# A change to a kernel

A Trainium2 kernel in raw Bass. Each change is traced through the code before it is run; then its result is given, and at the end why.

## The inputs

From the reference program:

~~~python
D_MODEL = 1024
BATCH = 1
SEQ = 256
DEPTH = 1
PLE_DIM = 256
EPS = 1e-6
ROPE_THETA = 10000.0
MOBA_HEADS = 8
MOBA_HEAD_DIM = 64
MOBA_BLOCK = 256
MOBA_TOPK = 3
MOBA_Q_CHUNK = 16
MOBA_WIDTH = MOBA_HEADS * MOBA_HEAD_DIM
MLA_HEADS = 8
MLA_Q_LORA = 256
MLA_KV_LORA = 128
MLA_NOPE_DIM = 64
MLA_ROPE_DIM = 32
MLA_V_DIM = 64
MLA_QK_DIM = MLA_NOPE_DIM + MLA_ROPE_DIM
MLA_WIDTH = MLA_HEADS * MLA_V_DIM
MLA_Q_BLOCK = 128
N_EXPERTS = 32
TOP_K = 4
D_EXPERT = 1024
SWIGLU_LIMIT = 7.0
SWIGLU_ALPHA = 1.702
EXPERT_ROW_BLOCK = 128
IN_SPLITS = (MOBA_WIDTH, MOBA_WIDTH, MOBA_WIDTH, MLA_Q_LORA, MLA_KV_LORA, MLA_ROPE_DIM, D_MODEL, D_MODEL)
D_IN = 3 * MOBA_WIDTH + MLA_Q_LORA + MLA_KV_LORA + MLA_ROPE_DIM + 2 * D_MODEL
CHUNK = 64
N_MEM = 256
MEM_HEADS = 4
MEM_HEAD_DIM = D_MODEL // MEM_HEADS
MIX_WIDTH = D_MODEL
HG_WIDTH = MIX_WIDTH // 2
HG_HEADS = 4
HG_HEAD_DIM = HG_WIDTH // HG_HEADS
SB_WIDTH = MIX_WIDTH - HG_WIDTH
SB_HEADS = 8
SB_BLOCK = 128
D_FF = 2816
def setup_inputs(seed=0):
    out = dict(first_inputs(seed))
    for name, value in second_inputs(seed + 1).items():
        if name != "x":
            out[name + "_2"] = value
    return out
def setup_inputs(seed=0):
    import zlib
    import numpy as np
    out = dict(_drawn_inputs(seed))
    spreads = {}
    factors = {'moba_q_norm': 3.197,
     'moba_k_norm': 4.007,
     'mla_q_lat_norm': 8.0,
     'mla_kv_lat_norm': 4.194,
     'mla_q_norm': 3.175,
     'mla_k_norm': 4.929,
     'b_gate_up': 8.0,
     'b_down': 8.0,
     'g_ple': 8.0,
     'ffn1_norm_2': 7.203,
     'mix_norm_2': 3.469,
     'hg_gnorm_2': 8.0,
     'sb_gnorm_2': 29.698,
     'mem_q_norm_2': 8.0,
     'mem_kv_norm_2': 8.0,
     'ffn2_norm_2': 22.838}
    for name, (base, spread) in spreads.items():
        noise = np.random.default_rng([zlib.crc32(name.encode()), seed]).standard_normal(out[name].shape)
        drawn = base * np.exp(spread * noise) if base else spread * noise
        out[name] = __import__('jax').numpy.asarray(drawn.astype(out[name].dtype))
    for name, factor in factors.items():
        out[name] = (out[name] * factor).astype(out[name].dtype)
    return out
~~~

## The kernel

This version passes the check below. Parts that the changes do not touch are left out, as marked.

~~~python
from contextlib import ExitStack
from typing import NamedTuple
import numpy as np
import concourse.bass as bass
from concourse import mybir
F32 = mybir.dt.float32
F32R = mybir.dt.float32r
BF16 = mybir.dt.bfloat16
I32 = mybir.dt.int32
ALU = mybir.AluOpType
ACT = mybir.ActivationFunctionType
AXX = mybir.AxisListType.X
S, D, EPS = 256, 1024, 1e-6
# ... lines 14 to 28 left out
    for half, cc, cs in ((32, C_RC, C_RS), (16, C_MC, C_MS)):
# ... lines 30 to 73 left out
class Plan:
    def __init__(self):
        self.parts, self.of = [], {}
        add = self.add
# ... lines 78 to 91 left out
        for e in range(NE + 1):
# ... lines 93 to 98 left out
            if e:
                add(("down", e - 1), [("w_down", 4 * k, 4, 0, 1024) for k in range(2)], e - 1, False)
# ... lines 101 to 110 left out
        for x, c0 in (("hv", 1024), ("hg", 1536)):
            add(x, [("w_in_2", 4 * i, 4, c0, 512) for i in range(2)])
# ... lines 113 to 118 left out
        self.ffn("ffn2")
        self.place()
    def add(self, key, parts, expert=-1, split=True):
        self.of[key] = [len(self.parts) + i for i in range(len(parts))]
        self.parts += [Part(name, expert, k0, k, c0, n, split) for name, k0, k, c0, n in parts]
    def ffn(self, f):
        for b in range(DFF // 256):
            for i, x in enumerate(("gate", "up")):
                self.add((f, x, b), [(f + "_w_gu_2", 0, 8, i * DFF + b * 256, 256)])
        for k in range(DFF // 256):
            self.add((f, "down", k), [(f + "_w_down_2", 2 * k, 2, 0, 1024)])
# ... lines 130 to 134 left out
    def place(self):
        first, crowded, behind = (self.of[k][0] for k in (("gate_up", 0), ("gate_up", CHECK), ("ple_gate", 0)))
        self.apart, self.aside = self.of["gate_up", 0][3], self.of["down", 0][0]
# ... lines 138 to 141 left out
        while i < len(self.parts):
# ... lines 143 to 156 left out
            for k, s in enumerate(slots):
# ... lines 158 to 167 left out
class Chunks:
    def __init__(self, chunks):
        self.chunks = chunks
    def __getitem__(self, at):
        p, k, cols = at
        return self.chunks[k][p, cols]
class Count:
    def __init__(self, name, sem, known):
        self.name, self.sem, self.known, self.new = name, sem, known, {}
        self.last = None
    def stage(self, name):
        self.at, self.n = self.sem(f"{self.name}_{name}_done"), 0
    def now(self, *keys):
        self.n += 1
        for k in keys:
            assert k not in self.new, k
            self.new[k] = (self.at, self.n)
        self.last = self.at, self.n
        return self.at, 1
# ... lines 187 to 197 left out
def build(nc, d, out, known):
    plan = Plan()
    parts, of = plan.parts, plan.of
    with ExitStack() as ctx:
# ... lines 202 to 207 left out
        def place(name, n, *types):
            o = at[0]
            at[0] += -(-4 * n // 64) * 64
            return [nc.alloc_sbuf_tensor_at(f"{name}{i}", [128, n * 2 if t == BF16 else n], t, offset=o)
                    for i, t in enumerate(types)]
# ... lines 213 to 215 left out
        (x_t,) = place("xres", 2 * D, F32)
# ... lines 217 to 228 left out
        PS = ctx.enter_context(nc.psum_tensor("PS", [128, 8, 512], F32))
# ... lines 230 to 237 left out
        def W(o, *shape):
            return view(Wt, o, shape)
# ... lines 240 to 255 left out
        def rows(w, k0, nk, c0, n):
            return w[k0 * 128:(k0 + nk) * 128, c0:c0 + n].rearrange("(k p) n -> p k n", p=128)
        stat_at = [0]
        def stats(n):
            o = stat_at[0]
            stat_at[0] += n
            assert stat_at[0] <= 640
            return stat[:, o:o + n]
# ... lines 264 to 271 left out
        def raw_chunk(i, kk):
            if i == plan.apart:
                return (W(6144, 2048), W(10240, 2048))[kk]
            return chunks(raw(i), i)[:, kk, :]
        def down_half(i, kk, dh):
            if i == plan.aside:
                return aside[kk][dh]
            return chunks(raw(i), i)[:, kk, dh * 512:(dh + 1) * 512]
        def hi(i):
            return held(ring_r, i, SLOT // 2)
        def lo(i):
            return held(ring_r, i, 0)
        aside = [[v[:, 0:512], v[:, 512:1024]] for v in (cst[:, C_HM:C_HM + 1024], W(12288, 1024), W(14336, 1024))]
        aside.append([more_t[:, 0:512], W(21632, 512)])
        def chunks(v, i):
            return v.rearrange("p (k n) -> p k n", k=parts[i].k)
        pe, act, dve, pool = (Count(n, sem, known.get(n)) for n in ("pe", "act", "dve", "pool"))
        def ready(i):
            if not parts[i].split:
                return in_memory(i)
            return (dve if plan.on_vector(i) else pool)["lo", i]
        (x_in0, x_in1, id_in, colv_in, rowv_in, tables_in, hm_in, bgu_in, bd_in, wr_in, p_in, mem_in, final_in, out_done) = (
# ... lines 294 to 299 left out
        tail = of["down", NE - 1][1]
# ... lines 301 to 307 left out
        xs = W(12096, 2, D)
        rx = stats(2)
# ... lines 310 to 332 left out
        ss_a, ss_l, ss_b = stats(32), stats(4), stats(32)
        ss_q, ss_k = ss_b[:, 0:16], ss_b[:, 16:32]
        mx_s, sm_s = {n: stats(16) for n in ("moba", "mla")}, {n: stats(16) for n in ("moba", "mla")}
        rq = stats(16)
        table_out, tables_out = stats(1), stats(12)
        SUMS = {n: stats(4) for n in ("out", "after", "ple", "mix", "mem", "ffn2", "final")}
        ss_of = {n: stats(2) for n in ("out", "after", "mem_s", "ple", "mix", "mem", "ffn2", "final")}
        hT32 = W(18240, 8, 256)
        hnl, hnh, rn = R32(0, 2, D), R32(2048, 2, D), ss_of["out"]
# ... lines 342 to 356 left out
        m8, nmx, sm_r = W(R0 + 400, 2, 8), stats(2), stats(2)
# ... lines 358 to 360 left out
        cs = stats(2)
# ... lines 362 to 375 left out
        normed = W(0, 2, D)
        KT, VM = 19968, 17920
        kT, vm = W(KT, 8, 256), W(VM, 2, 1024)
        mem, mem_sq = W(14336, D), W(KT, D)
# ... lines 380 to 384 left out
        hT = (R32(6144, 22, 256), R32(6144 + 5632, 22, 256))
# ... lines 386 to 407 left out
        lb, om, mxx, eb = stats(4), stats(4), stats(4), stats(4)
        ss_hg, ss_sb = stats(8), stats(16)
# ... lines 410 to 414 left out
        mixed = W(2048, 2, D)
        SBS = 64 ** -0.5
# ... lines 417 to 423 left out
        def pair(bp):
            return PS[:, bp:bp + 2, :].rearrange("p b (j t) -> p (b j) t", j=4)
        def hm(n):
            return bc(C(C_HM + n * 128, 128), [128, 8, 128], 1)
        def sb_bank(g):
            return 6 if g % 2 else 2
        def sb_views(g):
            return (W(768 * (g % 2), 2, 384), W(15360 + 768 * (g % 2), 2, 384),
                    PS[:, sb_bank(g):sb_bank(g) + 2, 0:384])
        m_qT, m_P, m_PT = W(10240, 8, 256), W(12288, 8, 256), W(14336, 2, 4, 256)
        oT = (R32(4096, 8, 256), R32(6144, 8, 256))
# ... lines 435 to 440 stand in the diff
        def moba_k(h, k0, k1):
            return qkTa[(h % 2) * 64:(h % 2) * 64 + 64, 4 + h // 2, k0:k1]
        def mla_q(h, q):
            return qkT[0:96, h, q * 128:(q + 1) * 128]
        def mla_k(h, k0, k1):
            return qkT[0:96, 8 + h, k0:k1]
        def tensor(e):
            def idle_products(bank, n):
                for _ in range(n):
                    e.matmul(PS[:, bank, :], notb[:, :], bc(notb[:, :], [128, 4, 128], 1), start=True, stop=True,
                             skip_group_check=True)
            def turn_pair(src, c0, m, bank, key):
                for c in range(m):
                    for h in range(2):
                        o = PS[:, bank, c * 256 + h * 128:c * 256 + h * 128 + 128]
                        t = e.transpose(o, src[:, h, (c0 + c) * 128:(c0 + c + 1) * 128], ident)
                t.then_inc(*pe.now(key))
            def tok(lT, of_w, h, o, key, chunk=None, nk=8):
                kper = nk // len(of_w)
                hs = slice(h * 128, (h + 1) * 128)
                for k in range(nk):
                    i, kk = of_w[k // kper], k % kper
                    if h == 0 and kk == 0:
                        e.wait_ge(*ready(i))
                    if chunk is not None and k % 2 == 0:
                        e.wait_ge(*dve[chunk, k // 2])
                    whi, wlo = chunks(hi(i), i), chunks(lo(i), i)
# ... lines 468 to 471 left out
            def tok_part(lT, of_w, part, h, o, key, waits=()):
                i, hs = of_w[part], slice(h * 128, (h + 1) * 128)
                nk = parts[i].k
                if h == 0 and i > 1:
                    e.wait_ge(*ready(i))
                whi, wlo = chunks(hi(i), i), chunks(lo(i), i)
                for kk in range(nk):
# ... lines 479 to 481 left out
                    if h == 0 and i in (0, 1):
                        e.wait_ge(*dve["lo", i, kk])
# ... lines 484 to 488 left out
            def feat(rT, i, bank, key, chunk=None):
                e.wait_ge(*ready(i))
                whi, wlo = chunks(hi(i), i), chunks(lo(i), i)
# ... lines 492 to 500 left out
            def feat_halves(rT, i, bank, key, chunk=None):
                e.wait_ge(*ready(i))
                whi, wlo = chunks(hi(i), i), chunks(lo(i), i)
# ... lines 504 to 521 left out
            def tok_both(lT, i, bank, key):
                e.wait_ge(*ready(i))
                whi, wlo = chunks(hi(i), i), chunks(lo(i), i)
# ... lines 525 to 532 left out
            def small(lT, nk, i, n0, n, h, o, key, last):
                e.wait_ge(*ready(i))
                w = chunks(raw(i), i)
# ... lines 536 to 539 left out
            def half_feat(rT, i, bank, kh, key, chunk=None):
                if kh == 0:
                    e.wait_ge(*ready(i))
                whi, wlo = chunks(hi(i), i), chunks(lo(i), i)
# ... lines 544 to 553 left out
            def into(name, base, key, rT, two, last, rsb):
# ... lines 555 to 572 left out
                for h in range(2):
                    t = e.matmul(PS[:, rsb, h * 128:(h + 1) * 128], ss_of[name][:, h:h + 1].to_broadcast([128, 128]), ident,
# ... lines 575 to 612 left out
            for h, x_in in enumerate((x_in0, x_in1)):
# ... lines 614 to 720 left out
            def logits(k):
                e.wait_ge(*(dve if k // 2 % 2 else act)["hT", k // 2, k % 2])
# ... lines 723 to 738 left out
            def biases(n):
                one_e = selb[0:96, n:n + 1].to_broadcast([96, 64])
                for bank, c0 in ((bank_g(n), 0), (bank_u(n), DE)):
                    for hf in range(2):
                        e.matmul(PS[hf * 64:hf * 64 + 64, bank, :], one_e, bgub[0:96, c0 + hf * 512:c0 + hf * 512 + 512],
                                 start=True, stop=False, skip_group_check=True)
            for i in range(4):
                e.wait_ge(*(dve if i % 2 else act)["hT", i, 1])
# ... lines 747 to 759 left out
            def gather(g, i, bank):
                for c in range(2):
                    for h in range(2):
                        if c == 0:
                            e.wait_ge(*dve["PG", g, h])
                        for z, half in enumerate((hnh, hnl)):
                            t = e.matmul(PS[:, bank, c * 256:(c + 1) * 256], half[:, h, 256 * i + c:256 * i + 256:2],
# ... lines 767 to 790 left out
            def gate_up(n):
# ... lines 792 to 800 left out
                for kp in range(4):
                    if n == 0 and kp < 3:
                        e.wait_ge(*dve["hnl", 1, min(kp + 1, 2)])
# ... lines 804 to 812 left out
                    e.wait_ge(*ready(w))
                    if i == 0:
                        e.wait_ge(*dve["XG", g, kp])
# ... lines 816 to 822 left out
                    t.then_inc(*pe.now(("w", w), *([("gu", n)] if kp == 3 else [])))
# ... lines 824 to 848 left out
            def down(n):
                for kp in range(2):
# ... lines 851 to 853 left out
                    if w != tail:
                        e.wait_ge(*ready(w))
                    for kk in range(4):
                        if w == tail:
                            e.wait_ge(*((tail_in[kk], 16) if kk < 3 else ready(w)))
                        for dh in range(2):
                            t = e.matmul(PS[dh * 64:dh * 64 + 64, BDN, :], HT[:, kk, kp * 64:kp * 64 + 64],
                                         down_half(w, kk, dh), start=kp == 0 and kk == 0,
                                         stop=kp == 1 and kk == 3, skip_group_check=True)
                    t.then_inc(*pe.now(("w", w), *([("dn", n)] if kp == 1 else [])))
            def combine(n):
                e.wait_ge(*dve["YR", n])
                for half in (YRh, YRl):
                    for h in range(2):
                        for dh in range(2):
                            p0 = dh * 64
                            t = e.matmul(PS[:, BY + 2 * h + dh, :], PW[n % 2][p0:p0 + 64, h * 128:(h + 1) * 128],
                                         half[p0:p0 + 64, :], start=False, stop=False, skip_group_check=True)
                t.then_inc(*pe.now(("comb", n)))
            def combine_last():
# ... lines 874 to 876 left out
                for dh in range(2):
                    for h in range(2):
                        p0 = dh * 64
                        for half in (YRh, YRl):
                            t = e.matmul(PS[:, BY + 2 * h + dh, :], PW[n % 2][p0:p0 + 64, h * 128:(h + 1) * 128],
                                         half[p0:p0 + 64, :], start=False, stop=half is YRl, skip_group_check=True)
# ... lines 883 to 906 left out
            def crowded():
# ... lines 908 to 912 left out
                with e.If(most > CAP):
                    for c in range(8):
                        for h in range(2):
                            o = PS[:, 4 + c // 2, (c % 2) * 256 + h * 128:(c % 2) * 256 + h * 128 + 128]
                            for half in (hnh, hnl):
                                m = e.matmul(o, half[:, h, c * 128:(c + 1) * 128].bitcast(F32), ident, start=half is hnh,
                                             stop=half is hnl, skip_group_check=True)
# ... lines 920 to 929 left out
            for n in range(NE):
# ... lines 931 to 943 left out
                if n:
# ... lines 945 to 948 left out
                    down(n - 1)
# ... lines 950 to 966 left out
            down(NE - 1)
# ... lines 968 to 986 left out
            def ffn(f, xT):
                for blk in range(1, 11):
                    for x in ("gate", "up"):
                        if blk == 1 and x == "up":
                            e.wait_ge(*dve[f + "N", 3])
                        if blk == 2 and x == "up":
                            e.wait_ge(*act[f, "silu", 0])
                            e.wait_ge(*dve[f, "hT", 0])
                        if blk > 2:
                            e.wait_ge(*(act[f, "silu", blk - 2] if x == "gate" else dve[f, "hT", blk - 2]))
                        feat_halves(xT, of[f, x, blk][0], ffn_bank(x, blk), (f, x, blk),
                                    f + "N" if blk == 1 and x == "gate" else None)
                e.wait_ge(*dve[f, "hT", 9])
                e.wait_ge(*act[f, "silu", 10])
                for kp in range(9):
                    w = of[f, "down", kp][0]
                    e.wait_ge(*ready(w))
                    e.wait_ge(*dve[f, "hT", kp])
                    for kk, h in ((0, 0), (0, 1), (1, 0), (1, 1)):
                        c, hs = 2 * kp + kk, slice(h * 128, (h + 1) * 128)
                        for q, (z, half) in enumerate(((0, hi(w)), (0, lo(w)), (1, hi(w)))):
                            for nb in range(2):
                                t = e.matmul(PS[:, 4 + 2 * h + nb, :], hT[z][:, c, hs],
                                             chunks(half, w)[:, kk, nb * 512:(nb + 1) * 512], start=c == 0 and q == 0,
                                             stop=False, skip_group_check=True)
                    t.then_inc(*pe.now(("w", w)))
            def ffn_last(f, h, nb, end=False):
                hs = slice(h * 128, (h + 1) * 128)
                for kp in (9, 10):
                    w = of[f, "down", kp][0]
                    if h + nb == 0:
                        e.wait_ge(*ready(w))
                        e.wait_ge(*dve[f, "hT", kp])
                    for kk in range(2):
                        for z, half in ((0, hi(w)), (0, lo(w)), (1, hi(w))):
                            t = e.matmul(PS[:, 4 + 2 * h + nb, :], hT[z][:, 2 * kp + kk, hs],
                                         chunks(half, w)[:, kk, nb * 512:(nb + 1) * 512], start=False,
                                         stop=kp == 10 and kk == 1 and z == 1, skip_group_check=True)
                    if end and kp == 9:
                        t.then_inc(*pe.now(("w", w)))
                t.then_inc(*pe.now((f, "down", h, nb), *([("w", w)] if end else [])))
            def ffn_two(f):
                return [(of[f, x, 0][0], i, (f, x, 0)) for i, x in enumerate(("gate", "up"))]
# ... lines 1030 to 1032 left out
            for nb, h in ((0, 0), (0, 1), (1, 0)):
                ffn_last("ffn1", h, nb)
            into("mix", 0, "mixT", mix_xT, [(of["qf", 2 + c][0], 4 + c, ("qf", 2 + c)) for c in range(2)],
                 lambda: ffn_last("ffn1", 1, 1, True), 7)
# ... lines 1037 to 1139 left out
            def out_product(kh, nb, h):
                w = of["out2", kh][nb]
                if h == 0:
                    e.wait_ge(*ready(w))
                hs, o = slice(h * 128, (h + 1) * 128), PS[:, 4 + 2 * nb + h, :]
                for kk in range(4):
# ... lines 1146 to 1148 left out
                    whi, wlo = chunks(hi(w), w), chunks(lo(w), w)
# ... lines 1150 to 1197 left out
            mem_values(0)
            mem_turn(2)
            mem_values(1)
            mem_turn(3)
            mem_values(2)
            mem_values(3)
            def mem_out(b, h):
                tok(oT, of["mem_o", b], h, PS[:, 2 * b + h, :], ("mem_o", b, h), "oT" if b + h == 0 else None)
            for b, h in ((0, 0), (0, 1), (1, 0)):
                mem_out(b, h)
            into("ffn2", 4, "ffn2T", xT, ffn_two("ffn2"), lambda: mem_out(1, 1), 2)
# ... lines 1209 to 1216 stand in the diff
                while made[0] <= i:
                    j = made[0]
                    made[0] += 1
                    if parts[j].split:
                        e.wait_ge(*in_memory(j))
                        e.copy(hi(j), raw(j)).then_inc(*act.now(("hi", j)))
            def turned(dst, i, bank, name, from_t, key):
                e.wait_ge(*pe[from_t])
                for c in range(2):
                    t = e.activation(dst[0][:, 2 * i + c, :], PS[:, bank, c * 256:(c + 1) * 256], ACT.Identity,
                                     scale=gain(name, 2 * i + c))
                    t.then_inc(*act.now((key, i, c)))
            def squares(name, h, nb, junk=None):
                e.wait_ge(*dve["x_" + name, h, nb])
                e.activation((normed if junk is None else junk)[:, h, nb * 512:(nb + 1) * 512], x[:, h, nb * 512:(nb + 1) * 512], ACT.Square,
                             accum_out=SUMS[name][:, 2 * h + nb:2 * h + nb + 1]).then_inc(*act.now(("sq_" + name, h, nb)))
            def root(name, h, ss):
                e.wait_ge(*dve["ms_" + name, h])
                e.activation(ss[:, h:h + 1], ss[:, h:h + 1], ACT.Sqrt).then_inc(*act.now(("root_" + name, h)))
            def exps(a, scale):
                e.wait_ge(*dve[a, "max1"])
                for o in range(8):
                    e.activation(P1[:, o, :], s1[:, o, :], ACT.Exp, bias=mx_s[a][:, o:o + 1], scale=scale if a == "moba" else rq[:, o:o + 1],
                                 accum_out=sm_s[a][:, o:o + 1]).then_inc(*act.now((a, "exp1", o)))
                e.wait_ge(*dve[a, "max0"])
                for o in range(8):
                    e.activation(P0[:, o, :], s0[:, o, :], ACT.Exp, bias=mx_s[a][:, 8 + o:9 + o], scale=scale if a == "moba" else rq[:, 8 + o:9 + o],
                                 accum_out=sm_s[a][:, 8 + o:9 + o]).then_inc(*act.now((a, "exp0", o)))
# ... lines 1245 to 1259 left out
            def squares_x(h, x_in):
                e.wait_ge(x_in, 16)
                e.activation(xs[:, h, :], x[:, h, :], ACT.Square,
                             accum_out=rx[:, h:h + 1]).then_inc(*act.now(("sq_xs", h)))
            def times_rx(o, ps, h, key):
                e.activation(o, ps, ACT.Identity, scale=rx[:, h:h + 1]).then_inc(*act.now(key))
# ... lines 1266 to 1270 left out
            def hi_chunks(i):
                for k in range(parts[i].k):
# ... lines 1273 to 1276 left out
                    e.copy(chunks(hi(i), i)[:, k, :], chunks(raw(i), i)[:, k, :]).then_inc(*act.now(("hi", i, k)))
# ... lines 1278 to 1284 left out
            e.activation(rx, rx, ACT.Sqrt).then_inc(*act.now("root_x"))
# ... lines 1286 to 1292 left out
            e.activation(W(SC, 32, 64), qk3, ACT.Square).then_inc(*act.now("sq_a"))
            hi_to(7)
            e.wait_ge(*dve["ms_a"])
            e.activation(ss_a, ss_a, ACT.Sqrt).then_inc(*act.now("root_a"))
# ... lines 1297 to 1302 left out
            for i, (c0, c1) in enumerate(((0, 256), (256, 384))):
                for h in range(2):
                    e.activation(lat[:, h, c0:c1], cc[:, h, c0:c1], ACT.Square,
                                 accum_out=ss_l[:, 2 * i + h:2 * i + h + 1]).then_inc(*act.now(("sq_l", i, h)))
            for i in range(2):
                e.wait_ge(*dve["ms_l", i])
                e.activation(ss_l[:, 2 * i:2 * i + 2], ss_l[:, 2 * i:2 * i + 2], ACT.Sqrt).then_inc(*act.now(("root_l", i)))
# ... lines 1310 to 1314 left out
            for h in range(2):
                e.wait_ge(*pe["gate", 0, h])
                e.activation(gates[:, h, 0:512], PS[:, 6 + h, :], ACT.Sigmoid,
                             scale=rx[:, h:h + 1]).then_inc(*act.now(("gate", 0, h)))
# ... lines 1319 to 1329 left out
            e.activation(W(SC, 16, 96), qb, ACT.Square).then_inc(*act.now("sq_qb"))
            hi_to(15)
            e.wait_ge(*dve["k_pe"])
            e.activation(W(SC + 1536, 16, 96), kb, ACT.Square).then_inc(*act.now("sq_kb"))
# ... lines 1334 to 1338 left out
            e.activation(ss_b, ss_b, ACT.Sqrt).then_inc(*act.now("root_b"))
            for h in range(2):
                e.wait_ge(*pe["gate", 2, h])
                e.activation(gates[:, h, 1024:1536], PS[:, 6 + h, :], ACT.Sigmoid,
                             scale=rx[:, h:h + 1]).then_inc(*act.now(("gate", 2, h)))
# ... lines 1344 to 1374 left out
            e.activation(table_out, ident[:, 0:1], ACT.Sqrt).then_inc(*act.now("table0"))
# ... lines 1376 to 1378 left out
            for h in range(2):
                squares("out", h, 0)
            e.wait_ge(*dve["bias_2", "rest"])
            e.copy(bgub[64:96, :], bgu[64:96, :]).then_inc(*act.now(("bias_2", 64)))
            def x_chunks(i):
                e.wait_ge(*pe["x_t", i])
                for c in range(2):
                    e.activation(hT32[:, 2 * i + c, :], PS[:, 4 + i, c * 256:c * 256 + 256], ACT.Identity,
                                 scale=gain("g_ffn", 2 * i + c)).then_inc(*act.now(("hT", i, c)))
            squares("out", 0, 1)
            x_chunks(0)
            squares("out", 1, 1)
            act.stage("experts")
            e.wait_ge(*dve["ms_out"])
            e.activation(rn, rn, ACT.Sqrt).then_inc(*act.now("root_out"))
            x_chunks(2)
            e.wait_ge(*dve["factor_out"])
            for h in range(2):
                e.activation(hnh[:, h, :], x[:, h, :], ACT.Identity, scale=rn[:, h:h + 1]).then_inc(*act.now(("hnh", h)))
# ... lines 1398 to 1408 left out
            def spilled(n):
                e.wait_ge(o_go["act"], 1)
                e.sem_clear(o_go["act"])
                for j in range(8):
                    e.wait_ge(o_v, 2 + 5 * j + 1)
                    e.activation(osg, ogm, ACT.Sigmoid, scale=1.702).then_inc(o_a, 1)
# ... lines 1415 to 1422 left out
            def memory_norm(h):
                e.wait_ge(mem_in, 16 * (h + 1))
                e.wait_ge(*dve["crowded"])
                e.activation(mem_sq, mem, ACT.Square, accum_out=ss_of["mem_s"][:, h:h + 1]).then_inc(*act.now(("sq_mem_s", h)))
                root("mem_s", h, ss_of["mem_s"])
            def beside(n):
                if n in MEM_T:
                    j = MEM_T.index(n)
                    e.wait_ge(*pe["beside", n])
                    for c in range(4):
                        k = 4 * (j % 2) + c
                        t = e.activation(mT[0][:, k, (j // 2) * 128:(j // 2) * 128 + 128], PS[:, BM, c * 128:(c + 1) * 128],
                                         ACT.Identity, scale=gain("mem_kv_norm_2", k))
# ... lines 1436 to 1450 left out
            for n in range(NE):
# ... lines 1452 to 1457 left out
                e.activation(sg, gm, ACT.Sigmoid, scale=1.702).then_inc(*act.now(("sg", n)))
# ... lines 1459 to 1480 left out
            rp = ss_of["after"]
            for nb in range(2):
                for h in range(2):
                    squares("after", h, nb, W(2048, 2, D))
            e.wait_ge(*dve["ms_after"])
            e.activation(rp, rp, ACT.Sqrt).then_inc(*act.now("root_after"))
            hi_to(of["ple_gate", 1][1])
            e.wait_ge(*dve["factor_after"])
            def ple_gate(b, h):
                e.wait_ge(*pe["ple", b, h])
                e.activation(PS[:, 2 * b + h, :], PS[:, 2 * b + h, :], ACT.Sigmoid,
                             scale=rp[:, h:h + 1]).then_inc(*act.now(("ple", b, h)))
            def factor_root(name):
                e.wait_ge(*dve["ms_" + name])
                e.activation(ss_of[name], ss_of[name], ACT.Sqrt).then_inc(*act.now("root_" + name))
# ... lines 1496 to 1507 left out
            for h in range(2):
                squares("ple", h, 0)
# ... lines 1510 to 1513 left out
            squares("ple", 0, 1)
            ple_gate(1, 1)
            e.activation(table_out, ident[:, 0:1], ACT.Sqrt).then_inc(*act.now("table2"))
            squares("ple", 1, 1)
# ... lines 1518 to 1523 left out
            def ffn(f):
                for blk in range(11):
# ... lines 1526 to 1540 left out
                    e.copy(hT[0][:, 2 * blk:2 * blk + 2, :],
                           two(PS[:, 1, :]) if blk == 0 else ffn_halves("up", blk)[0]).then_inc(*act.now((f, "hT", blk)))
                if f == "ffn1":
# ... lines 1544 to 1546 left out
                    e.activation(notb[:, :], nge, ACT.Identity, scale=1e30).then_inc(*act.now("notb"))
                e.activation(table_out, ident[:, 0:1], ACT.Sqrt).then_inc(*act.now(f + "_table"))
                for kp in range(11):
                    hi_to(min(of[f, "down", kp][0] + 3, len(parts) - 1))
            act.stage("ffn1")
            ffn("ffn1")
            for h in range(2):
                squares("mix", h, 0)
            for i in range(2):
                turned(mix_xT, i, i, "mix_norm_2", ("mixT", i), "mixT")
            for h in range(2):
                squares("mix", h, 1)
# ... lines 1559 to 1572 left out
            def sq_copy(c, bank):
                e.wait_ge(*pe["sqk", c])
                e.activation(sq_[:, 2 * c:2 * c + 2, :], PS[:, bank, :].rearrange("p (c t) -> p c t", c=2), ACT.Identity,
                             scale=SBS).then_inc(*act.now(("sqk", c)))
# ... lines 1577 to 1585 left out
            def sb_exp(g):
# ... lines 1587 to 1592 left out
                e.activation(l, l, ACT.Exp, scale=-1.0).then_inc(*act.now(("sb_exp", g)))
# ... lines 1594 to 1664 left out
            e.activation(W(EEO, 16, 64), so16, ACT.Square).then_inc(*act.now("sq_sb"))
            table(ACT.Sqrt, "table_sqrt")
            hi_to(of["out2", 0][0])
            e.wait_ge(*dve["ms_sb"])
            e.activation(ss_sb, ss_sb, ACT.Sqrt).then_inc(*act.now("root_sb"))
            table(ACT.Silu, "table_silu2")
            tok_copy("hg", 1)
            table(ACT.Sqrt, "table_sqrt2")
# ... lines 1673 to 1675 left out
            e.activation(W(EO, 8, 128), PS[:, 0:2, :].rearrange("p h (g d) -> p (h g) d", g=4),
                         ACT.Square).then_inc(*act.now("sq_hg"))
            e.wait_ge(*dve["ms_hg"])
            e.activation(ss_hg, ss_hg, ACT.Sqrt).then_inc(*act.now("root_hg"))
# ... lines 1680 to 1683 left out
            for h in range(2):
                squares("mem", h, 0)
            for i in range(2):
                turned(oT, i, i, "mem_q_norm_2", ("mem_qT", i), "mem_qT")
            for h in range(2):
                squares("mem", h, 1)
# ... lines 1690 to 1695 left out
            def mem_exps(hd):
                e.wait_ge(*dve["mem_max", hd])
                for h in range(2):
                    e.activation(m_P[:, 2 * hd + h, :], m_s[:, 2 * hd + h, :], ACT.Exp, bias=m_mx[hd][:, h:h + 1], scale=m_scale,
                                 accum_out=m_sm[hd][:, h:h + 1]).then_inc(*act.now(("mem_exp", hd, h)))
# ... lines 1701 to 1720 left out
            table(ACT.Sqrt, "table4")
            hi_to(of["mem_o", 1][1] + 1)
            for h in range(2):
                squares("ffn2", h, 0)
            for i in range(2):
                turned(xT, i, 4 + i, "ffn2_norm_2", ("ffn2T", i), "ffn2T")
            hi_to(of["mem_o", 1][1] + 2)
            for h in range(2):
                squares("ffn2", h, 1)
            factor_root("ffn2")
            for i in (2, 3):
                turned(xT, i, 4 + i, "ffn2_norm_2", ("ffn2T", i), "ffn2T")
            hi_to(of["mem_o", 1][1] + 4)
            factor_row("ffn2", 2)
            renormed("ffn2", 4, xT2)
# ... lines 1736 to 1744 stand in the diff
                while made[0] <= i:
                    j = made[0]
                    made[0] += 1
                    if parts[j].split and plan.on_vector(j):
                        e.wait_ge(*act["hi", j])
                        e.tensor_tensor(lo(j), raw(j), hi(j).bitcast(F32), ALU.subtract).then_inc(*dve.now(("lo", j)))
            def turned(dst, i, bank, name, key):
                e.wait_ge(*act[key, i, 1])
                for c in range(2):
                    t = e.scalar_tensor_tensor(out=dst[1][:, 2 * i + c, :], in0=PS[:, bank, c * 256:(c + 1) * 256],
# ... lines 1755 to 1761 left out
            def mean_square(ss, n, key):
                e.tensor_scalar(ss, ss, 1.0 / n, EPS, ALU.mult, ALU.add).then_inc(*dve.now(key))
            def inverse(ss, root):
                e.wait_ge(*act[root])
                e.reciprocal(ss, ss).then_inc(*dve.now(("inv", root)))
                e.wait_ge(*dve.last)
            def normalize(name, h, ss, src, dst, key, sums=None):
                if sums is None:
                    e.wait_ge(*act["sq_" + name, h])
                else:
                    e.wait_ge(*act["sq_" + sums, h, 1])
                    e.tensor_tensor(ss[:, h:h + 1], SUMS[sums][:, 2 * h:2 * h + 1], SUMS[sums][:, 2 * h + 1:2 * h + 2],
                                    ALU.add).then_inc(*dve.now(("sum_" + name, h)))
                    e.wait_ge(*dve.last)
                mean_square(ss[:, h:h + 1], D, ("ms_" + name, h))
                inverse(ss[:, h:h + 1], ("root_" + name, h))
                e.tensor_scalar(dst[:, h, :], src[:, h, :], ss[:, h:h + 1], None, ALU.mult).then_inc(*dve.now((key, h)))
            def head_squares(ss, v, g, dd, o, key):
# ... lines 1780 to 1782 left out
                e.tensor_reduce(ss, sq, AXX, ALU.add).then_inc(*dve.now((key, "sum")))
# ... lines 1784 to 1793 left out
            def masked_max(a, scale):
# ... lines 1795 to 1797 left out
                for n, part, of_part, c0 in (("1", s1[:, :, 128:256], s1, 0), ("0", s0, s0, 8)):
                    e.tensor_tensor(part, part, cm, ALU.add).then_inc(*dve.now((a, "mask" + n)))
                    e.wait_ge(*dve.last)
                    e.tensor_reduce(mx[:, c0:c0 + 8], of_part, AXX, ALU.max).then_inc(*dve.now((a, "top" + n)))
                    e.wait_ge(*dve.last)
                    m = mx[:, c0:c0 + 8]
                    if a == "moba":
                        t = e.tensor_scalar(m, m, -scale, None, ALU.mult)
                    else:
                        t = e.scalar_tensor_tensor(out=m, in0=m, scalar=-1.0, in1=rq[:, c0:c0 + 8], op0=ALU.mult, op1=ALU.mult)
                    t.then_inc(*dve.now((a, "max" + n)))
            def token_factor(rn, sums, key):
                e.tensor_tensor(rn, sums[:, 0:4:2], sums[:, 1:4:2], ALU.add).then_inc(*dve.now("sum_" + key))
                e.wait_ge(*dve.last)
                mean_square(rn, D, "ms_" + key)
                e.wait_ge(*act["root_" + key])
                e.reciprocal(rn, rn).then_inc(*dve.now("factor_" + key))
            def probs(a, n):
                c0, p = (0, P1) if n else (8, P0)
                sm = sm_s[a][:, c0:c0 + 8]
                e.wait_ge(*act[a, f"exp{n}", 7])
                e.reciprocal(sm, sm).then_inc(*dve.now((a, "inv", n)))
# ... lines 1820 to 1832 left out
            def lo_chunks(i):
                for k in range(parts[i].k):
                    e.wait_ge(*act["hi", i, k])
                    e.tensor_tensor(chunks(lo(i), i)[:, k, :], chunks(raw(i), i)[:, k, :], chunks(hi(i), i)[:, k, :].bitcast(F32),
                                    ALU.subtract).then_inc(*dve.now(("lo", i, k)))
# ... lines 1838 to 1843 left out
            mean_square(rx, D, "ms_x")
            e.wait_ge(*act["root_x"])
            e.reciprocal(rx, rx).then_inc(*dve.now("rx"))
# ... lines 1847 to 1850 left out
            mean_square(ss_a, 64, "ms_a")
            lo_to(7)
            inverse(ss_a, "root_a")
# ... lines 1854 to 1861 left out
            for i, (n, last) in enumerate(((256, 1), (128, 1))):
                e.wait_ge(*act["sq_l", i, 1])
                mean_square(ss_l[:, 2 * i:2 * i + 2], n, ("ms_l", i))
            lo_to(8)
            for i in range(2):
                inverse(ss_l[:, 2 * i:2 * i + 2], ("root_l", i))
            for h in range(2):
                for i, (c0, c1) in enumerate(((0, 256), (256, 384))):
                    t = e.tensor_scalar(lat[:, h, c0:c1], cc[:, h, c0:c1], ss_l[:, 2 * i + h:2 * i + h + 1], None, ALU.mult)
# ... lines 1871 to 1908 left out
            mean_square(ss_b, 96, "ms_b")
# ... lines 1910 to 1915 left out
            inverse(ss_b, "root_b")
# ... lines 1917 to 1968 left out
            def residual(name, h, nb, bank, key, scale=None):
                e.wait_ge(*pe[key])
                o = x[:, h, nb * 512:(nb + 1) * 512]
                if scale is None:
                    t = e.tensor_tensor(o, PS[:, bank, :], o, ALU.add)
                else:
                    t = e.scalar_tensor_tensor(out=o, in0=PS[:, bank, :], scalar=scale, in1=o, op0=ALU.mult, op1=ALU.add)
# ... lines 1976 to 1984 left out
            def x_chunks(i):
                e.wait_ge(*pe["x_t", i])
                for c in range(2):
                    e.tensor_scalar(hT32[:, 2 * i + c, :], PS[:, 4 + i, c * 256:c * 256 + 256], gain("g_ffn", 2 * i + c), None,
                                    ALU.mult).then_inc(*dve.now(("hT", i, c)))
# ... lines 1990 to 1995 left out
            token_factor(rn, SUMS["out"], "out")
            x_chunks(3)
            def normed_rest(h, part):
                c0, c1 = ((0, 256), (256, 512), (512, D))[part]
                e.wait_ge(*act["hnh", h])
                e.scalar_tensor_tensor(out=hnl[:, h, c0:c1], in0=x[:, h, c0:c1], scalar=rn[:, h:h + 1],
                                       in1=hnh[:, h, c0:c1].bitcast(F32), op0=ALU.mult,
# ... lines 2003 to 2079 left out
            def memory_norm(h):
                ss = ss_of["mem_s"][:, h:h + 1]
                e.wait_ge(*act["sq_mem_s", h])
                mean_square(ss, D, ("ms_mem_s", h))
                inverse(ss, ("root_mem_s", h))
                e.tensor_scalar(mem, mem, ss, None, ALU.mult).then_inc(*dve.now(("mem_n", h)))
# ... lines 2086 to 2111 left out
            e.reciprocal(sm_r, sm_r).then_inc(*dve.now("coef_i"))
# ... lines 2113 to 2116 left out
            for z, v in enumerate((coef, c_rest, c_rest)):
# ... lines 2118 to 2167 left out
            token_factor(ss_of["after"], SUMS["after"], "after")
# ... lines 2169 to 2175 left out
            def factor(name):
                e.wait_ge(*act["sq_" + name, 1, 1])
                token_factor(ss_of[name], SUMS[name], name)
# ... lines 2179 to 2209 left out
            def lower_bound():
# ... lines 2211 to 2217 left out
                e.reciprocal(eb, eb).then_inc(*dve.now("lb_inv"))
# ... lines 2219 to 2222 left out
            def ffn(f):
                for blk in range(11):
# ... lines 2225 to 2243 left out
                    e.wait_ge(*act[f, "hT", blk])
                    e.wait_ge(*dve.last)
                    hv, lv = (z[:, 2 * blk:2 * blk + 2, :] for z in hT)
                    e.tensor_tensor(lv, u, hv.bitcast(F32), ALU.subtract).then_inc(*dve.now((f, "hT", blk)))
                if f == "ffn1":
                    lower_bound()
                for kp in range(9):
                    lo_to(min(of[f, "down", kp][0] + 3, len(parts) - 1))
                lo_to(min(of[f, "down", 10][0] + 2, len(parts) - 1))
            def ffn_out(f, after, h, nb):
                residual(after, h, nb, 4 + 2 * h + nb, (f, "down", h, nb), 0.5)
            dve.stage("ffn1")
            ffn("ffn1")
            for nb, h in ((0, 0), (0, 1), (1, 0)):
                ffn_out("ffn1", "mix", h, nb)
            for i in range(2):
                turned(mix_xT, i, i, "mix_norm_2", "mixT")
            ffn_out("ffn1", "mix", 1, 1)
# ... lines 2262 to 2369 left out
            def out_norm(what, v, ss, s2, dst, dd, key):
                e.wait_ge(*act["sq_" + what])
                e.tensor_reduce(ss, s2, AXX, ALU.add).then_inc(*dve.now("sum_" + what))
                e.wait_ge(*dve.last)
                mean_square(ss, dd, "ms_" + what)
                inverse(ss, "root_" + what)
                e.tensor_tensor(dst, v, bc(ss, [128, 1024 // dd, dd], 2), ALU.mult).then_inc(*dve.now(key))
# ... lines 2377 to 2408 left out
            def mem_probs(hd):
                P = m_P[:, 2 * hd:2 * hd + 2, :]
                e.wait_ge(*act["mem_exp", hd, 1])
                e.reciprocal(m_sm[hd], m_sm[hd]).then_inc(*dve.now(("mem_inv", hd)))
# ... lines 2413 to 2437 left out
            for h in range(2):
                residual("ffn2", h, 0, h, ("mem_o", 0, h))
            lo_to(of["mem_o", 1][1] + 1)
            residual("ffn2", 0, 1, 2, ("mem_o", 1, 0))
            for i in range(2):
                turned(xT, i, 4 + i, "ffn2_norm_2", "ffn2T")
            residual("ffn2", 1, 1, 3, ("mem_o", 1, 1))
            lo_to(of["mem_o", 1][1] + 2)
            factor("ffn2")
            for i in (2, 3):
                turned(xT, i, 4 + i, "ffn2_norm_2", "ffn2T")
            lo_to(of["mem_o", 1][1] + 3)
            renormed("ffn2", 4, "ffn2_norm_2", xT2, "ffn2N")
            dve.stage("ffn2")
# ... lines 2452 to 2468 stand in the diff
                while made[0] <= i:
                    j = made[0]
                    made[0] += 1
                    if parts[j].split and not plan.on_vector(j):
                        e.wait_ge(*act["hi", j])
                        e.tensor_tensor(lo(j), raw(j), hi(j).bitcast(F32), ALU.subtract).then_inc(*pool.now(("lo", j)))
            pool.stage("split")
            e.wait_ge(*act["qk", 0])
            e.dma_start(rowv[:, :], d["rowv"].to_broadcast([128, ROW_N])).then_inc(rowv_in, 16)
            e.dma_start(cst[:, 128:C_HM], d["cst"][:, 128:C_HM]).then_inc(tables_in, 16)
            e.wait_ge(tables_in, 16)
# ... lines 2480 to 2510 left out
            e.dma_start(final_g, d["final_norm_2"].to_broadcast([128, D])).then_inc(final_in, 16)
        def sync(e):
# ... lines 2513 to 2515 left out
            def load_before(i):
                while made[0] < len(plan.loads) and plan.loads[made[0]][0] < i:
# ... lines 2518 to 2522 left out
                    if p.name in PACKED:
                        src = w[p.c0 // p.n].rearrange("p (k n) -> p k n", k=p.k)
                    elif p.expert < 0:
                        src = rows(w, p.k0, p.k, p.c0, p.n)
# ... lines 2527 to 2530 left out
                    if j == 0:
                        e.dma_start(chunks(raw(0), 0)[:, 0:2, :], src[:, 0:2, :]).then_inc(first_in, 16)
                        e.dma_start(chunks(raw(0), 0)[:, 2:4, :], src[:, 2:4, :]).then_inc(loaded[0], 16)
# ... lines 2534 to 2537 left out
                    elif j == plan.aside:
                        e.wait_ge(*pe["logits"])
                        e.wait_ge(*act["bias_2", 64])
                        for k, v in enumerate((cst[:, C_HM:C_HM + 1024], W(12288, 1024), W(14336, 1024))):
# ... lines 2542 to 2544 left out
                    elif j == tail:
                        for k in range(3):
                            e.dma_start(chunks(raw(j), j)[:, k, :], src[:, k, :]).then_inc(tail_in[k], 16)
                        e.dma_start(chunks(raw(j), j)[:, 3, :], src[:, 3, :]).then_inc(in_memory(j)[0], 16)
# ... lines 2549 to 2552 left out
                    else:
# ... lines 2554 to 2556 left out
                        e.dma_start(chunks(raw(j), j), src).then_inc(in_memory(j)[0], 16)
# ... lines 2558 to 2571 left out
                    e.wait_ge(o_pe, 8 + j if j < 2 else 9 + j - 1)
                    src = d["w_down"][bass.ds(n, 1), j * 256:(j + 1) * 256, :]
                    e.dma_start(ob2[j % 2], src.rearrange("a (k p) m -> p (a k) m", p=128)).then_inc(o_dma[j % 2], 16)
                e.wait_ge(o_v, 2 + 8 * 5 + 4)
            e.wait_ge(*dve["counts"])
            most = e.value_load(cnt[0:1, 32:33], min_val=0, max_val=S)
            with e.If(most > CAP):
                e.wait_ge(*pe["comb", CHECK - 2])
                with e.Fori(0, NE) as n:
                    m = e.value_load(cnt[0:1, bass.ds(n, 1)], min_val=0, max_val=S)
                    with e.If(m > CAP):
# ... lines 2583 to 2591 stand in the diff
            block.vector(vector)
            block.scalar(scalar)
            block.gpsimd(gpsimd)
        return {c.name: c.table() for c in (pe, act, dve, pool)}
def kernel(**inputs):
    import concourse.bacc as bacc
    from concourse.bass_utils import run_bass_kernel_spmd
    a = {k: np.asarray(v) for k, v in inputs.items()}
    arrays = {}
    for n in BIG:
        v = a[n]
# ... lines 2603 to 2612 left out
    arrays["final_norm_2"] = np.ascontiguousarray(a["final_norm_2"].reshape(1, D))
    arrays["colv"] = np.ascontiguousarray(np.concatenate([a[n].reshape(-1, 128).T for n, _ in COLV], axis=1))
    arrays["rowv"] = np.ascontiguousarray(np.concatenate([a[n].reshape(1, -1) for n, _ in ROWV], axis=1))
    known = {}
    for _ in range(2):
# ... lines 2618 to 2620 left out
        out = nc.dram_tensor("out_0", (S, D), F32, kind="ExternalOutput").ap()
        known = build(nc, d, out, known)
    r = run_bass_kernel_spmd(nc, [{f"in_{n}": v for n, v in arrays.items()}], core_ids=[0])
    return r.results[0]["out_0"].reshape(1, S, D)
~~~

## The check

Each version is built for the chip and then run in the instruction-level simulator with its race detector on. The run must end, and the outputs must be finite and agree with the reference within bounds. A version can fail by a data race, a semaphore race, a deadlock, NaN or inf, wrong values, a read of memory that it has not written, or a refusal by the build. The simulator fills memory that was never written with NaN and refuses most reads of bytes that still belong to an earlier tile.

## Change 1, to the kernel above

~~~diff
--- before.py
+++ after.py
@@ -435,6 +435,10 @@
         m_s = PS[:, 0:4, :].rearrange("p b (j k) -> p (b j) k", j=2)
         m_scale = 256 ** -0.5
         final_g = W(KT, 1024)
+        end_junk = W(2048, 2, D)
+        end_pieces = [((0, 512), (512, 512)) for h in range(2)]
+        end_sums = [[stats(1) for _ in pieces] for pieces in end_pieces]
+        end_shares = [[stats(1) for _ in pieces] for pieces in end_pieces]
         m_mx, m_sm = [stats(2) for _ in range(4)], [stats(2) for _ in range(4)]
         def moba_q(h, q):
             return qkTa[(h % 2) * 64:(h % 2) * 64 + 64, h // 2, q * 128:(q + 1) * 128]
@@ -1209,8 +1213,19 @@
             pe.stage("ffn2")
             ffn("ffn2", xT2)
             for h in range(2):
-                for nb in range(2):
-                    ffn_last("ffn2", h, nb)
+                for n, (c0, cols) in enumerate(end_pieces[h]):
+                    o = PS[:, 4 + 2 * h + c0 // 512, c0 % 512:c0 % 512 + cols]
+                    for kp in (9, 10):
+                        w = of["ffn2", "down", kp][0]
+                        if h + n == 0:
+                            e.wait_ge(*ready(w))
+                            e.wait_ge(*dve["ffn2", "hT", kp])
+                        for kk in range(2):
+                            for z, half in ((0, hi(w)), (0, lo(w)), (1, hi(w))):
+                                t = e.matmul(o, hT[z][:, 2 * kp + kk, h * 128:(h + 1) * 128],
+                                             chunks(half, w)[:, kk, c0:c0 + cols], start=False,
+                                             stop=kp == 10 and kk == 1 and z == 1, skip_group_check=True)
+                    t.then_inc(*pe.now(("end", h, n)))
         def scalar(e):
             made = [0]
             def hi_to(i):
@@ -1736,9 +1751,16 @@
             act.stage("ffn2")
             ffn("ffn2")
             for h in range(2):
-                for nb in range(2):
-                    squares("final", h, nb)
-                root("final", h, ss_of["final"])
+                for n, (c0, cols) in enumerate(end_pieces[h]):
+                    e.wait_ge(*dve["x_end", h, n])
+                    e.activation(end_junk[:, h, c0:c0 + cols], x[:, h, c0:c0 + cols], ACT.Square,
+                                 accum_out=end_sums[h][n]).then_inc(*act.now(("sq_end", h, n)))
+                e.wait_ge(*dve["end_share", h, len(end_pieces[h]) - 1])
+                ss = ss_of["final"][:, h:h + 1]
+                e.activation(ss, end_shares[h][-1], ACT.Sqrt).then_inc(*act.now(("root_end", h)))
+                e.wait_ge(*dve["end_factor", h])
+                e.activation(normed[:, h, 0:512], normed[:, h, 0:512], ACT.Identity,
+                             scale=ss).then_inc(*act.now(("result", h)))
         def vector(e):
             made = [0]
             def lo_to(i):
@@ -2452,17 +2474,29 @@
             ffn("ffn2")
             e.wait_ge(final_in, 16)
             for h in range(2):
-                for nb in range(2):
-                    ffn_out("ffn2", "final", h, nb)
                 ss = ss_of["final"][:, h:h + 1]
-                e.wait_ge(*act["sq_final", h, 1])
-                e.tensor_tensor(ss, SUMS["final"][:, 2 * h:2 * h + 1], SUMS["final"][:, 2 * h + 1:2 * h + 2],
-                                ALU.add).then_inc(*dve.now(("sum_final", h)))
+                for n, (c0, cols) in enumerate(end_pieces[h]):
+                    o = x[:, h, c0:c0 + cols]
+                    e.wait_ge(*pe["end", h, n])
+                    e.scalar_tensor_tensor(out=o, in0=PS[:, 4 + 2 * h + c0 // 512, c0 % 512:c0 % 512 + cols], scalar=0.5,
+                                           in1=o, op0=ALU.mult, op1=ALU.add).then_inc(*dve.now(("x_end", h, n)))
+                    if n == 0:
+                        e.wait_ge(*dve.last)
+                        e.tensor_tensor(normed[:, h, 0:512], x[:, h, 0:512], final_g[:, 0:512],
+                                        ALU.mult).then_inc(*dve.now(("end_first", h)))
+                        e.wait_ge(*act["sq_end", h, 0])
+                        e.tensor_scalar(end_shares[h][0], end_sums[h][0], 1.0 / D, EPS, ALU.mult,
+                                        ALU.add).then_inc(*dve.now(("end_share", h, 0)))
+                for n in range(1, len(end_pieces[h])):
+                    e.wait_ge(*act["sq_end", h, n])
+                    e.wait_ge(*dve["end_share", h, n - 1])
+                    e.scalar_tensor_tensor(out=end_shares[h][n], in0=end_sums[h][n], scalar=1.0 / D, in1=end_shares[h][n - 1],
+                                           op0=ALU.mult, op1=ALU.add).then_inc(*dve.now(("end_share", h, n)))
+                e.wait_ge(*act["root_end", h])
+                e.reciprocal(ss, ss).then_inc(*dve.now(("end_factor", h)))
                 e.wait_ge(*dve.last)
-                mean_square(ss, D, ("ms_final", h))
-                inverse(ss, ("root_final", h))
-                e.scalar_tensor_tensor(out=normed[:, h, :], in0=x[:, h, :], scalar=ss, in1=final_g, op0=ALU.mult,
-                                       op1=ALU.mult).then_inc(*dve.now(("result", h)))
+                e.scalar_tensor_tensor(out=normed[:, h, 512:1024], in0=x[:, h, 512:1024], scalar=ss, in1=final_g[:, 512:1024],
+                                       op0=ALU.mult, op1=ALU.mult).then_inc(*dve.now(("result", h)))
         def gpsimd(e):
             made = [0]
             def lo_to(i):
@@ -2583,9 +2617,11 @@
                         spilled(n)
             load_before(len(parts))
             for h in range(2):
+                e.wait_ge(*act["result", h])
+                e.dma_start(out[h * 128:(h + 1) * 128, 0:512], normed[:, h, 0:512]).then_inc(out_done, 16)
                 e.wait_ge(*dve["result", h])
-                e.dma_start(out[h * 128:(h + 1) * 128, :], normed[:, h, :]).then_inc(out_done, 16)
-            e.wait_ge(out_done, 32)
+                e.dma_start(out[h * 128:(h + 1) * 128, 512:1024], normed[:, h, 512:1024]).then_inc(out_done, 16)
+            e.wait_ge(out_done, 64)
         with nc.Block() as block:
             block.sync(sync)
             block.tensor(tensor)
~~~

### Trace

1. The hunks, in order.
- Names: `end_junk = W(2048, 2, D)` (words 2048 to 4095), `end_pieces` (two pieces of 512 columns per half), and `end_sums` and `end_shares`, 8 new columns of `stat`.
- tensor: the four `ffn_last("ffn2", ...)` calls become a loop over pieces on banks 4 to 7, with keys `("end", h, n)`.
- scalar: squares go into `end_junk` and sums into `end_sums`. The root reads `end_shares[h][-1]`, and a new Identity scales `normed[:, h, 0:512]` in place.
- vector: residual, product with `final_g`, shares, reciprocal, and second-half result.
- sync: four half-width stores, with `out_done` waited at 64.

2. Space in `stat`. The assertion is `stat_at[0] <= 640`. Printed calls before the new ones: rx 2, ss_a/l/b 68, mx/sm 64, rq 16, tables 13, SUMS 28, ss_of 16, nmx and sm_r 4, cs 2, lb group 16, hg and sb 24. That is 253. The new 8 and the m_mx/m_sm 16 give 277. Some calls may sit in left-out lines, but the growth is only 8 columns. `end_junk` is a view and takes no new space.

3. PE loop by hand. h=0,n=0: c0=0, `o = PS[:, 4, 0:512]`. It waits for parts 9 and 10 and for `dve["ffn2","hT",9]` and `[...,10]`, as `ffn_last` did when `h + nb == 0`. n=1: c0=512, bank 5, columns 0:512, weight columns 512:1024. h=1: banks 6 and 7. Each piece is 2 x 2 x 3 = 12 matmuls with `start=False`, onto the partial sums that `ffn` left in `PS[:, 4 + 2 * h + nb, :]`. `stop` falls on kp=10, kk=1, z=1, which is the last matmul. The arithmetic is that of the removed calls.
   Does a removed increment leave a waiter? The old calls had `end=False`, so no `("w", w)` was made there. The printed reader of `(f, "down", h, nb)` is `ffn_out`, whose ffn2 use is removed too.

4. PSUM bank overlap. DVE reads bank 4 after `pe["end", 0, 0]` while PE writes bank 5, then 6 and 7. No PE write returns to bank 4. Each DVE read waits for its own piece, and the increment is on the piece's last matmul; the Trainium skill's TensorE page says matmuls complete in program order. The two engines never meet in one bank.

5. Who else holds words 2048 to 4095? The printed views there are `mixed`, `hnl` (`R32(2048, 2, D)`) and the "after" junk, all of earlier stages. `hT` starts at 6144 and `final_g` at 19968. The places of `xT` and `xT2` are left out. Suppose `xT2` lies there: could the Square overwrite it while PE reads it? The Square waits for `dve["x_end", h, n]`, that instruction waits for `pe["end", h, n]`, and all `feat_halves` matmuls precede that on PE and complete first. DVE scratch of ffn2 would also precede x_end, and ACT scratch was consumed before `dve["ffn2","hT",10]`, on which PE waited. Every printed route is ordered. Pool's printed access to W here is only the `final_g` load.

6. `normed`, words 0 to 2047. Formerly ACT wrote it first as junk; now DVE's `end_first` is the first writer. Its printed earlier ACT writes (the default junk of `squares("ffn2", ...)`) are ordered: DVE waited for `act["root_ffn2"]` in `token_factor`, issued after those squares. PE readers, if any, are closed by `pe["end", h, 0]`. ACT's Square now goes to `end_junk`, so it does not overwrite the product in `normed`. That possible value fault closes.

7. Vector, h=0. x_end(0,0) is followed by `e.wait_ge(*dve.last)`, then `end_first` reads x[:,0,0:512]. The `final_in` wait stands before the loop. Then `act["sq_end",0,0]`; share0 = sum0/1024 + EPS. Then x_end(0,1). Next loop, n=1: wait for sq_end(0,1) and for `dve["end_share",0,0]`; share1 = sum1/1024 + share0. The total is mean square plus EPS, once. Each `[128,1]` read-after-write has its wait, which matters because the vector page warns that DRAIN gives no visibility.
   Then `act["root_end",0]`, reciprocal, `dve.last`, and the second-half product. That product reads x[:,0,512:1024] written by x_end(0,1), an earlier increment of the same DVE counter, so the last wait covers it.

8. Scalar, h=0. It waits x_end(0,0), squares, waits x_end(0,1), squares, waits end_share(0,1), takes Sqrt into ss, then waits end_factor. Can this cycle? DVE needs sq_end(0,0) before issuing x_end(0,1), and ACT has issued it already. DVE needs sq_end(0,1) before share1, and ACT issues it before waiting for share1. root_end precedes the reciprocal and end_factor follows it. The final DVE product does not wait for ACT's result. h=1 repeats with nothing left open, so no cycle appears.

9. In-place Identity. Does it see `end_first`? The wait on `end_factor` has a count above that of `end_first` on the same DVE counter, and DVE is strict FIFO, so the product is finished. It reads ss after the reciprocal; the DVE product reads ss at the same time, which is a read beside a read. Columns 0:512 belong to ACT and 512:1024 to DVE, so their writes are disjoint. ss of h=1 is another column, written by a later root. Operands are fp32 in SBUF with a `[128,1]` scale, legal for ACT. DVE's PSUM read has one PSUM tensor input only.

10. Does the table set matter? Sqrt is loaded after the last silu, and Square and Identity are cheap filler functions in every set per the Trainium skill's ScalarE page. The result is x·g·(1/root) in another order of rounding, a difference of fp32 ulps.

11. Sync. Per h: `act["result", h]`, store of columns 0:512; `dve["result", h]`, store of the rest. ACT's and DVE's keys live in different `Count` objects, so the uniqueness assertion holds; `end_share` keys have distinct (h, n). Stores: 4 x 16 = 64, matching the wait. No intermediate value of `out_done` is waited on, so sharing it is safe under the DMA page's warning. All 256 x 1024 outputs are covered.

12. Removed waits. The old `sq_final`, `ms_final` and `root_final` keys are replaced on both sides, and the old `inverse` wait on root is now `act["root_end", h]`. `SUMS["final"]` merely stays unused.

13. Weighing. No fault is met in the printed lines. The riskiest new access is ACT's in-place scaling of `normed[:, h, 0:512]`, closed by `e.wait_ge(*dve["end_factor", h])` on one side and sync's `e.wait_ge(*act["result", h])` on the other. The remaining doubt is the left-out occupants of words 2048 to 4095, mostly covered by step 5. The forecast is that the version passes.

Verdict before the run: it passes the check (chance of passing: 91 in 100).

### Result

The version passed the check. It also gave the right result on a Trainium2 chip.

## Why change 1 passed

A near version failed with a data race:

~~~text
PsumBankConflict: PSUM bank conflict (core 0): DVE READ(PS) and the earlier PE WRITE(PS) both use PSUM bank 7, partitions 0-31, and nothing orders them: the earlier instruction is PE instruction #7090 and engine DVE is only synchronized with PE instructions through #7078.
Prior Instruction I-9277 :  PE Matmult out=[dt.float32@PS_set+3840:[[4096, 128], [1, 256]]] in=[dt.float32r@ring1_50_set+7936:[[24576, 128], [1, 256]], dt.float32r@work1_52_set+17280:[[22400, 128], [1, 128]]] start_tensor_calc=False stop_tensor_calc=True tile_size=(128, 128) tile_position=(0, 0)  update:S[pe_ffn2_done]++1
[cut]
~~~

From that version to this one:

~~~diff
--- before.py
+++ after.py
@@ -437,5 +437,5 @@
         final_g = W(KT, 1024)
         end_junk = W(2048, 2, D)
-        end_pieces = (((0, 512), (512, 512)), ((0, 512), (512, 256), (768, 256)))
+        end_pieces = [((0, 512), (512, 512)) for h in range(2)]
         end_sums = [[stats(1) for _ in pieces] for pieces in end_pieces]
         end_shares = [[stats(1) for _ in pieces] for pieces in end_pieces]
~~~

The place most easily broken is the PSUM hand-over at the end. PE writes a piece into `PS[:, 4 + 2 * h + c0 // 512, ...]`, and DVE reads that piece after `e.wait_ge(*pe["end", h, n])` while PE goes on to the next one. What keeps this right is `end_pieces = [((0, 512), (512, 512)) for h in range(2)]`: every piece is a whole bank, so the four pieces take banks 4, 5, 6 and 7. PE never writes again into a bank that DVE has been released to read.

The near version cut the second half's last 512 columns into `(512, 256), (768, 256)`. Both have `c0 // 512` equal to 1, so both use bank 7. The message's write at `PS_set+3840` is 7 x 512 + 256, the piece at c0=768. DVE is synchronized through #7078 and the write is #7090: 12 instructions later, matching the 12 matmuls of one piece. The DVE read is likely the residual of piece (1, 1), at columns 0 to 255 of bank 7; the message does not name it.

The deciding rule is in the message and in the Trainium skill's page on PSUM: two engines on one bank and quadrant must be ordered, even at disjoint columns. The near version on a chip: not run.

The trace in hindsight. The forecast was right. Step 4 decided it: "No PE write returns to bank 4", with each later piece in its own bank. Its reasoning fits the near version's failure, although step 13 ranked the in-place scaling of `normed` as riskier.

Step 10 is false in "Square and Identity are cheap filler functions in every set per the Trainium skill's ScalarE page": the page lists relu, copy, identity and abs as fillers, and does not list Square. The page says the compiler back end places a load before each activation that needs one.

The sums in steps 2, 3 and 11 recount correctly: 253 and 277 columns, 12 matmuls, 64. The possible left-out `stats` calls of step 2 and the left-out occupants of words 2048 to 4095 of step 5 rested on unseen lines; the pass settles both for the build and the race detector.

To carry over. When a change cuts a PSUM result into pieces that one engine reads while TensorE writes the next, compute the bank of each piece and check that no later write enters a bank already released for reading, even at other columns, unless that write is ordered after the read.
